# A change to a kernel

A Trainium2 kernel in Tile for eight cores. Each change is traced through the code before it is run; then its result is given, and at the end why.

## The inputs

From the reference program:

~~~python
D_MODEL = 1024
BATCH = 1
SEQ = 512
DEPTH = 1
N_META = 16
CHUNK = 128
PAD = CHUNK - N_META
RET_HEADS = 4
RET_DK = D_MODEL // RET_HEADS
RET_DV = 2 * RET_DK
SB_HEADS = D_MODEL // 64
SB_DH = 64
D_FF = -(-8 * D_MODEL // (3 * 256)) * 256
ROPE_BASE = 10000.0
NORM_EPS = 1e-6
GN_EPS = 1e-5
PROJ_SPLIT = (
    RET_HEADS * RET_DK,
    RET_HEADS * RET_DK,
    RET_HEADS * RET_DV,
    RET_HEADS * RET_DV,
    SB_HEADS * SB_DH,
    SB_HEADS * SB_DH,
    SB_HEADS * SB_DH,
    D_MODEL,
    D_MODEL,
)
PROJ_WIDTH = sum(PROJ_SPLIT)
kernel_name = "hybrid_retention_stickbreaking_block"
_drawn_inputs = setup_float32
def setup_float32(seed: int = 0) -> dict:
    key = jax.random.key(0)
    ks = jax.random.split(key, 12)
    f32 = jnp.float32
    nrm = lambda k, shape, fan: jax.random.normal(k, shape, f32) * (fan ** -0.5)
    gain = lambda k: 1.0 + 0.02 * jax.random.normal(k, (DEPTH, D_MODEL), f32)
    return {
        "x": jax.random.normal(ks[0], (BATCH, SEQ, D_MODEL), f32),
        "meta_tokens": jax.random.normal(ks[1], (N_META, D_MODEL), f32),
        "w_in": nrm(ks[2], (DEPTH, D_MODEL, PROJ_WIDTH), D_MODEL),
        "w_ret_out": nrm(ks[3], (DEPTH, RET_HEADS * RET_DV, D_MODEL), RET_HEADS * RET_DV),
        "w_sb_out": nrm(ks[4], (DEPTH, SB_HEADS * SB_DH, D_MODEL), SB_HEADS * SB_DH),
        "w_out": nrm(ks[5], (DEPTH, D_MODEL, D_MODEL), D_MODEL),
        "w_ffn_in": nrm(ks[6], (DEPTH, D_MODEL, 2 * D_FF), D_MODEL),
        "w_ffn_out": nrm(ks[7], (DEPTH, D_FF, D_MODEL), D_FF),
        "norm_mix_pre": gain(ks[8]),
        "norm_mix_post": gain(ks[9]),
        "norm_ffn_pre": gain(ks[10]),
        "norm_ffn_post": gain(ks[11]),
    }
def setup_float32(seed=0):
    import zlib
    import numpy as np
    out = dict(_drawn_inputs(seed))
    spreads = {}
    factors = {'norm_mix_post': 3.466, 'norm_ffn_pre': 3.518, 'norm_ffn_post': 4.904}
    for name, (base, spread) in spreads.items():
        noise = np.random.default_rng([zlib.crc32(name.encode()), seed]).standard_normal(out[name].shape)
        drawn = base * np.exp(spread * noise) if base else spread * noise
        out[name] = __import__('jax').numpy.asarray(drawn.astype(out[name].dtype))
    for name, factor in factors.items():
        out[name] = (out[name] * factor).astype(out[name].dtype)
    return out
def setup_inputs():
    return {k: jnp.asarray(v).astype(jnp.bfloat16) for k, v in setup_float32(0).items()}
~~~

## The kernel

This version passes the check below. Parts that the changes do not touch are left out, as marked.

~~~python
import numpy as np
import ml_dtypes
from concourse import mybir, bass
from concourse.libnrt import PhysicalAddress, get_dma_mask_from_physical, logical_to_physical_core_id
AF = mybir.ActivationFunctionType
ALU = mybir.AluOpType
BF = mybir.dt.bfloat16
F32 = mybir.dt.float32
ALL = [list(range(8))]
NEG = -1.0e30
def input_shard_spec():
    return {}
def _tables():
    bf = ml_dtypes.bfloat16
    half = 128
    inv = 10000.0 ** (-np.arange(half, dtype=np.float64) / half)
    pos = np.concatenate([np.arange(512) + 16, np.arange(16)]).astype(np.float64)
    ang = inv[:, None] * pos[None, :]
    rot = np.concatenate([np.cos(ang), np.sin(ang)], axis=1)
    decay = np.zeros((4, 128, 1024))
    s = np.arange(128)[:, None].astype(np.float64)
    t = np.arange(512)[None, :].astype(np.float64)
    for h in range(4):
        lg = np.log1p(-(2.0 ** (-5.0 - h)))
        decay[h, :, :512] = np.where(t >= s, np.exp(lg * np.maximum(t - s, 0)), 0.0) / 16.0
        decay[h, :16, 512:] = np.exp(lg * (16 + t - s[:16])) / 16.0
    i = np.arange(128)
    ident = np.eye(128)
    tri = -(i[:, None] >= i[None, :]).astype(np.float64)
    ones = -np.ones((128, 128))
    mask = np.where(i[:, None] >= i[None, :], NEG, 0.0)
    quad = (i[:, None] % 32 == i[None, :] % 32).astype(np.float64)
    sel = np.zeros((128, 256))
    for a in range(2):
        for q in range(4):
            sel[4 * a + q, 128 * a + 32 * q:128 * a + 32 * q + 32] = 1.0
    pair = (i[:, None] % 64 == i[None, :] % 64).astype(np.float64)
    seg = lambda n: np.concatenate([np.full((n, 16), v) for v in (1, 0, 2, 0)], axis=1)
    trim = np.zeros((128, 64))
    trim[0:16, 0:16] = trim[32:48, 32:48] = tri[:16, :16]
    mats = np.concatenate([ident, tri, ones, mask, trim, -1.0 * (seg(128) == 1), -1.0 * (seg(128) == 2), np.zeros((128, 64)), quad, sel], axis=1)
    return rot.astype(bf), decay.astype(bf), mats.astype(bf)
def kernel(tc, ins, outs):
    nc = tc.nc
    rot_np, decay_np, mats_np = _tables()
    rot_d = nc.inline_tensor(rot_np, name="rot_tab")
    decay_d = nc.inline_tensor(decay_np, name="decay_tab")
    mats_d = nc.inline_tensor(mats_np, name="mats_tab")
    pid = nc.sync.partition_id()
    head = pid // 2
    x, meta = ins["x"], ins["meta_tokens"]
    w_in = ins["w_in"]
    import contextlib
    with contextlib.ExitStack() as es:
        es.enter_context(tc.manual_schedule(engines={mybir.EngineType.PE, mybir.EngineType.Activation, mybir.EngineType.DVE, mybir.EngineType.Pool, mybir.EngineType.SP}))
        pool = es.enter_context(tc.sbuf_pool(name="sb", bufs=1))
        ps = es.enter_context(tc.psum_pool(name="ps", bufs=8))
        tags = {"scr": "kq", "xown": "xm", "th": "w_sq", "yc": "w_sk", "sgo": "w_sv", "kraw": "td", "sbr": "ysT", "gt": "td",
                "h2T": "wz", "tg": "xm", "xs": "t0", "xbuf": "t0", "h2allB": "t4", "w_qk": "t4", "w_fo1": "w_ro", "w_fo2": "w_so", "scr2": "hnT", "w_f": "spaT", "rallA": "t6", "rallB": "t7",
                "r1": "t6", "r2": "t7", "actA": "r3", "krc": "tb", "qrc": "tb", "krs": "tc", "qrs": "tc", "ysnd": "rot",
                "diag": "tb", "trawA": "skT", "trawB": "grawA", "rbA": "tc", "rbB": "qr"}
        def T(shape, dt, name):
            return pool.tile(shape, dt, name=name, tag=tags.get(name, name))
        def P(shape=(128, 512), dt=F32):
            return ps.tile(list(shape), dt, name="bank", tag="bank")
        load = nc.sync.dma_start
        def after(ld, other):
            tc.add_manual_dep(ld.ins, other.ins.name, mybir.DependencyInfo(mybir.DependencyClass.Sync, mybir.DependencyReason.DATA), reason="load after exchange")
        mats = T([128, 9, 128], BF, "mats")
        xs = T([128, 4, 1024], BF, "xs")
        load(out=xs[:, 0, :], in_=x[0, 0:128, :])
        nc.scalar.dma_start(out=mats[:, 0, :], in_=mats_d[:, 0:128])
        for c in range(1, 4):
            load(out=xs[:, c, :], in_=x[0, 128 * c:128 * (c + 1), :])
        gcol = T([16, 128], BF, "gcol")
        nc.scalar.dma_start(out=gcol[0:8, :], in_=ins["norm_mix_pre"][0, :].rearrange("(k p) -> k p", p=128))
        nc.scalar.dma_start(out=gcol[8:16, :], in_=ins["norm_ffn_pre"][0, :].rearrange("(k p) -> k p", p=128))
        xm = T([16, 1024], BF, "xm")
        ident, tri, nones, mask = (mats[:, i, :] for i in range(4))
        qsel = [mats[:8, 7 + a, :] for a in range(2)]
        trim = mats[:64, 4, 0:64]
        nonem = (mats[:, 4, 64:128], mats[:, 5, 0:64])
        def wload(name, col0, n, mult):
            t = T([128, 8, n], BF, name)
            load(out=t[:], in_=w_in[0, :, bass.ds(mult * n + col0, n)].rearrange("(k p) c -> p k c", p=128))
            return t
        w_sq = T([128, 8, 128], BF, "w_sq")
        for a in range(2):
            load(out=w_sq[:, 4 * a:4 * a + 4, :], in_=w_in[0, 512 * a:512 * a + 512, bass.ds(pid * 128 + 6144, 128)].rearrange("(k p) c -> p k c", p=128))
        load(out=xm[:], in_=meta[:, :])
        w_sk = wload("w_sk", 7168, 128, pid)
        load(out=mats[:, 1:9, :], in_=mats_d[:, 128:1152].rearrange("p (a b) -> p a b", a=8))
        w_sv = wload("w_sv", 8192, 128, pid)
        w_qk = T([128, 8, 256], BF, "w_qk")
        load(out=w_qk[:], in_=w_in[0, :, bass.ds((pid + 1) % 2 * 1024 + head * 256, 256)].rearrange("(k p) c -> p k c", p=128))
        rot = T([128, 2, 528], BF, "rot")
        load(out=rot[:], in_=rot_d[:, :].rearrange("p (a t) -> p a t", a=2))
        w_rv = wload("w_rv", 2048, 256, pid)
        dec = T([128, 2, 512], BF, "dec")
        nc.gpsimd.memset(dec[:, 1, :], 0.0)
        load(out=dec[:, 0, :], in_=decay_d[bass.ds(head, 1), :, 0:512].rearrange("o p t -> p (o t)"))
        load(out=dec[:16, 1, :], in_=decay_d[bass.ds(head, 1), 0:16, 512:1024].rearrange("o p t -> p (o t)"))
        w_rg = wload("w_rg", 4096, 256, pid)
        w_g = T([128, 8, 256], BF, "w_g")
        load(out=w_g[:], in_=w_in[0, :, bass.ds(pid % 2 * 1024 + pid // 2 * 256 + 9216, 256)].rearrange("(k p) c -> p k c", p=128))
        xo = T([128, 2, 256], BF, "xo")
        gmf = T([128, 2, 256], BF, "gmf")
        gmp, gfp = gmf[:, 0, :], gmf[:, 1, :]
        for q in range(4):
            c = slice(256 * q, 256 * q + 256)
            load(out=xo[32 * q:32 * q + 32], in_=x[0].rearrange("(a s) c -> s a c", a=2)[bass.ds(pid * 32, 32), :, c])
        grow = T([8, 256], BF, "grow")
        for i, g in enumerate(("norm_mix_post", "norm_ffn_post")):
            load(out=grow[4 * i:4 * i + 4, :], in_=ins[g][0, :].rearrange("(q c) -> q c", q=4))
        wz = T([128, 512], BF, "wz")
        nc.vector.memset(wz[:], 0.0)
        def warm(n):
            b = P()
            for i in range(n):
                nc.tensor.matmul(b[:], lhsT=wz[:, 0:128], rhs=wz[:], start=i == 0, stop=i == n - 1)
        warm(8)
        nhalf = T([128, 8], F32, "nhalf")
        nc.gpsimd.memset(nhalf[:], -0.5)
        hnT = T([128, 8, 528], BF, "hnT")
        junk = T([128, 1024], BF, "junk")
        junk2 = T([128, 1024], BF, "junk2")
        gpf = T([128, 16], F32, "gpf")
        tiny = T([128, 1], F32, "tiny")
        nc.gpsimd.memset(tiny[:], 0.0)
        nc.scalar.activation(tiny[:], tiny[:], AF.Softplus)
        ssq = T([128, 5], F32, "ssq")
        nc.gpsimd.memset(ssq[:], 1.0)
        pts = [P((128, 2, 512), BF) for _ in range(4)]
        def square(eng, src, p, c):
            if eng == "a":
                nc.scalar.activation(junk[:p], src, AF.Square, accum_out=ssq[:p, c:c + 1])
            else:
                nc.vector.scalar_tensor_tensor(junk2[:p], src, 1.0, src, op0=ALU.mult, op1=ALU.mult, accum_out=ssq[:p, c:c + 1])
        ptg = P((128, 16), BF)
        gpre, gffn = gpf[:, 0:8], gpf[:, 8:16]
        for c in range(4):
            if c == 3:
                nc.tensor.transpose(ptg[:], gcol[:], ident[:16, :16])
                nc.vector.tensor_copy(gpf[:], ptg[:])
            for k in range(8):
                nc.tensor.transpose(pts[k // 2][:, k % 2, 128 * c:128 * c + 128], xs[:, c, 128 * k:128 * k + 128], ident)
        square("a", xs[:, 0, :], 128, 0)
        korder = (2, 0, 3, 1, 6, 4, 7, 5)
        for k in korder:
            if k in (0, 1, 4):
                nc.scalar.activation(hnT[:, k, 0:512], pts[k // 2][:, k % 2, :], AF.Copy, scale=gpf[:, k:k + 1])
            else:
                nc.vector.tensor_scalar(hnT[:, k, 0:512], pts[k // 2][:, k % 2, :], gpf[:, k:k + 1], None, op0=ALU.mult)
        square("d", xs[:, 1, :], 128, 1)
        square("a", xs[:, 2, :], 128, 2)
        square("a", xm[:], 16, 4)
        quadm = T([128, 128], F32, "quadm")
        nc.gpsimd.tensor_copy(quadm[:], mats[:, 6, :])
        ms5 = T([128, 5], F32, "ms5")
        rs5 = T([128, 5], F32, "rs5")
        rsq = T([128, 5], F32, "rsq")
        def rest_of_norms():
            ptm = P((128, 8, 16), BF)
            for k in range(8):
                nc.tensor.transpose(ptm[:, k, :], xm[:, 128 * k:128 * k + 128], ident[:16, :16])
            nc.vector.tensor_tensor(hnT[:, :, 512:528], ptm[:], gpre.unsqueeze(2).to_broadcast([128, 8, 16]), op=ALU.mult)
            square("d", xs[:, 3, :], 128, 3)
            nc.vector.tensor_scalar(ms5[:], ssq[:], 1.0 / 1024, 1e-6, op0=ALU.mult, op1=ALU.add)
            nc.gpsimd.tensor_tensor(rs5[:], ms5[:], nhalf[:, 0:5], op=ALU.pow)
        def projT(w, lo, with_meta=False, ks=range(8)):
            b = P()
            for k in ks:
                nc.tensor.matmul(b[:], lhsT=w[:, k, lo:lo + 128], rhs=hnT[:, k, 0:512], start=k == ks[0], stop=k == ks[-1])
            m = None
            if with_meta:
                m = P((128, 16))
                for k in range(8):
                    nc.tensor.matmul(m[:], lhsT=w[:, k, lo:lo + 128], rhs=hnT[:, k, 512:528], start=k == 0, stop=k == 7)
            return b, m
        def vproj(w, n):
            b = P((128, 512 // n, n))
            for c in range(4):
                for k in range(8):
                    nc.tensor.matmul(b[:, c, :], lhsT=hnT[:, k, 128 * c:128 * c + 128], rhs=w[:, k, :], start=k == 0, stop=k == 7)
            return b
        def meta_T(w, lo, m):
            for k in range(8):
                nc.tensor.matmul(m, lhsT=w[:, k, lo:lo + 128], rhs=hnT[:, k, 512:528], start=k == 0, stop=k == 7)
        def halfproj(w, a, es=(0, 1), b=None, ks=range(8)):
            b = P((128, 2, 256)) if b is None else b
            for e in es:
                for k in ks:
                    nc.tensor.matmul(b[:, e, :], lhsT=w[:, k, 128 * e:128 * e + 128], rhs=hnT[:, k, 256 * a:256 * a + 256], start=k == 0, stop=k == 7)
            return b
        sent = {}
        def exchange(cc, n, dst, src, **pattern):
            sent[n] = cc, cc.remote_dma_broadcast_einops(dst, src, remote_sem=cc.sems[int(n[1:])], **pattern), dst
            return cc.last_trigger
        def receive(*ns):
            for n in ns:
                cc, i, dst = sent[n]
                cc.wait_inc(cc.sems[int(n[1:])], i, acquire=[dst])
# ... lines 203 to 264 left out
        def phys(arm, r):
            return logical_to_physical_core_id(arm.logical - arm.logical % 8 + r, arm.node_id_4, trn_type="TRN2")
        def send(cc, n, arm, r, src, dst):
            pd = phys(arm, r)
            mask = get_dma_mask_from_physical(arm.pa.phys, pd)
            pa = PhysicalAddress.from_phys(pd)
            cc.remote_dma_fused([bass.RemoteDMATransfer(dma_engine_mask=mask, src=bass.Src(src), dst=bass.Dst(dst, rid=pa.rid, pnc=pa.pnc, write_sem=cc.sems[n].sem))])
        def lanes(arm, r, to):
            return bin(get_dma_mask_from_physical(phys(arm, r), phys(arm, to))).count("1")
# ... lines 274 to 280 left out
        w_fo = [T([128, 8, 1024], BF, "w_fo0")]
        wf = ins["w_ffn_out"][0].rearrange("(r q) c -> q r c", q=352)
        def rows(t, src, k0, n=4):
            return load(out=t[:, k0:k0 + n, :], in_=src[0, 128 * k0:128 * (k0 + n), :].rearrange("(k p) c -> p k c", p=128))
        vpid = nc.vector.partition_id()
        def kq_select():
            nc.vector.tensor_copy(kr[:, :, 0:528], kq[:, bass.ds(vpid % 2, 1), :].rearrange("p o (a t) -> p (o a) t", a=2))
            nc.vector.tensor_copy(qr[:], kq[:, bass.ds((vpid + 1) % 2, 1), :].rearrange("p o (a t) -> p (o a) t", a=2)[:, :, 0:512])
        def q0(j):
            return max(j - 1, 0) * 128
        def nrow(j):
            return 16 if j == 0 else 128
        banks = [[(0, 1, 0)], [(1, 1, 0)], [(0, 2, 0), (0, 4, 384)], [(1, 2, 0), (1, 4, 384)], [(0, 3, 0)], [(1, 3, 0)]]
        where = {(h, j): (i, lo) for i, bk in enumerate(banks) for h, j, lo in bk}
# ... lines 295 to 297 left out
        def view(t, h, j, lo, hi):
            i, c = where[h, j]
            return t[:, i, c + lo - q0(j):c + hi - q0(j)]
        def zmm(group, tiles, final):
            todo = [(t, e) for t, i in zip(tiles, group) for e in banks[i]]
            todo.sort(key=lambda te: te[1][2])
            for t, (h, j, lo) in todo:
                n = 512 - q0(j)
                k0 = 128 * (j - 1)
                nc.tensor.matmul(t[:, lo:lo + n], lhsT=skT[64 * h:64 * h + 64, k0:k0 + 128], rhs=sqT[64 * h:64 * h + 64, q0(j):512], start=lo == 0, stop=False)
            for t, (h, j, lo) in todo:
                nc.tensor.matmul(t[:, lo:lo + 128], lhsT=ident, rhs=mask, start=False, stop=final and (lo > 0 or j != 2))
        def soft(group):
            tiles = [P() for _ in group]
            zmm(group, tiles, True)
            for t, i in zip(tiles, group):
                nc.scalar.activation(sp[:, i, 0:wide[i]], t[:, 0:wide[i]], AF.Softplus)
        def zmeta(stop):
            t = P()
            nc.tensor.matmul(t[:64, :], lhsT=skm[:], rhs=sqT[:], start=True, stop=stop)
            return t
        soft((0, 1, 2, 3, 4, 5))
        t = zmeta(True)
        nc.scalar.activation(sp[:64, 6, :], t[:64, :], AF.Softplus)
        nc.scalar.activation(tiny[:], tiny[:], AF.Exp)
        r3 = T([128, 2, 512], BF, "r3")
        r2 = T([128, 2, 512], BF, "r2")
        r1 = T([128, 2, 512], BF, "r1")
        for h in range(2):
            for dst, j, src in ((r3, 3, None), (r2, 2, r3), (r1, 1, r2)):
                a0, a1 = q0(j), q0(j) + 128
                nc.vector.tensor_copy(dst[:, h, a0:a1], view(sp, h, j, a0, a1))
                other = view(sp, h, 4, 384, 512) if src is None else src[:, h, a1:512]
                nc.vector.tensor_tensor(dst[:, h, a1:512], view(sp, h, j, a1, 512), other, op=ALU.add)
        def attn(group):
            tiles = [P() for _ in group]
            zmm(group, tiles, False)
            for t, i in zip(tiles, group):
                for h, j, lo in banks[i]:
                    n = 512 - q0(j)
                    nc.tensor.matmul(t[:, lo:lo + n], lhsT=tri, rhs=sp[:, i, lo:lo + n], start=False, stop=j == 4)
                    if j < 4:
                        src, t0 = {1: (r2, 128), 2: (r3, 256), 3: (None, 384)}[j]
                        rhs = view(sp, h, 4, 384, 512) if src is None else src[:, h, t0:512]
                        nc.tensor.matmul(t[:, lo + t0 - q0(j):lo + n], lhsT=nones, rhs=rhs, start=False, stop=j != 2)
                nc.scalar.activation(aT[:, i, 0:wide[i]], t[:, 0:wide[i]], AF.Exp)
        def attn_meta():
            t = zmeta(False)
            nc.tensor.matmul(t[:64, :], lhsT=trim, rhs=sp[:64, 6, :], start=False, stop=False)
            for h in range(2):
                nc.tensor.matmul(t[:64, :], lhsT=nonem[h], rhs=r1[:, h, :], start=False, stop=h == 1)
            nc.scalar.activation(aT[:64, 6, :], t[:64, :], AF.Exp)
        marks = {}
        mso, rso, rsh, r2n, sso2, csum = (T([128, 2], F32, n) for n in ("mso", "rso", "rsh", "r2n", "sso2", "csum"))
        def own_norm():
            for a in range(2):
                nc.vector.scalar_tensor_tensor(junk2[:, 0:256], xo[:, a, :], 1.0, xo[:, a, :], op0=ALU.mult, op1=ALU.mult, accum_out=sso2[:, a:a + 1])
            bo = P((128, 2))
            nc.tensor.matmul(bo[:], lhsT=quadm[:], rhs=sso2[:], start=True, stop=True)
            nc.vector.tensor_scalar(csum[:], bo[:], 1024e-6, None, op0=ALU.add)
            nc.vector.tensor_scalar(mso[:], csum[:], 1.0 / 1024, None, op0=ALU.mult)
            nc.gpsimd.tensor_tensor(rso[:], mso[:], nhalf[:, 0:2], op=ALU.pow)
            nc.vector.tensor_scalar(rsh[:], rso[:], 0.5, None, op0=ALU.mult)
            nc.vector.scalar_tensor_tensor(r2n[:], rso[:], -1.0 / 512, rso[:], op0=ALU.mult, op1=ALU.mult)
        def own_rows():
            bgain = P((128, 2, 256))
            for a in range(2):
                nc.tensor.matmul(bgain[:, a, :], lhsT=qsel[a], rhs=grow[:], start=True, stop=True)
            nc.scalar.activation(gmf[:], bgain[:], AF.Copy)
        rv = T([128, 5, 256], BF, "rv")
        nc.gpsimd.memset(rv[:, 0, :], 0.0)
        rvm = T([128, 2, 16], BF, "rvm")
        def rv_meta():
            m = P((128, 2, 16))
            for e in range(2):
                meta_T(w_rv, 128 * e, m[:, e, :])
            nc.scalar.activation(rvm[:], m[:], AF.Copy)
        def rv_meta_T():
            t = P((16, 256), BF)
            for e in range(2):
                nc.tensor.transpose(t[:, 128 * e:128 * e + 128], rvm[:, e, :], ident)
            nc.scalar.activation(rv[:16, 0, :], t[:], AF.Copy)
        def rv_mm(b, c, ks=range(8)):
            for k in ks:
                nc.tensor.matmul(b[:, c % 2, :], lhsT=hnT[:, k, 128 * c:128 * c + 128], rhs=w_rv[:, k, :], start=k == 0, stop=k == 7)
        def rv_copy(a, b):
            nc.scalar.activation(rv[:, 1 + 2 * a:3 + 2 * a, :], b[:], AF.Copy)
        graw = [T([128, 2, 256], BF, "graw" + n) for n in "AB"]
        th = T([128, 2, 512], BF, "th")
        sgo = T([128, 2, 512], BF, "sgo")
        rsh_b = lambda a: rsb[:, 256 * a:256 * a + 256].unsqueeze(1).to_broadcast([128, 2, 256])
        def gate_send(a, b):
            marks['g', a] = nc.vector.tensor_tensor(graw[a][:], b[:], rsh_b(a), op=ALU.mult)
            return exchange(*((cc2, "b8") if a else (cc1, "a0")), gall[a][:], own2(graw[a][:]), **A2A)
        tg = T([128, 2, 512], BF, "tg")
        def gate_own(a):
            g = gall[a][:].rearrange("p r e f -> p (r e f)")
            nc.scalar.activation(tg[:, a, :], g, AF.Tanh, scale=0.5)
        def gate_own2(a):
            nc.vector.scalar_tensor_tensor(sgo[:, a, :], tg[:, a, :], 1.0, gall[a][:].rearrange("p r e f -> p (r e f)"), op0=ALU.add, op1=ALU.mult)
        traw = [T([128, 2, 256], BF, "traw" + n) for n in "AB"]
        gt = T([128, 2, 256], F32, "gt")
        def merge_gate(a, b):
            nc.vector.tensor_tensor(gt[:], b[:], rsh_b(a), op=ALU.mult)
            marks["t", a] = nc.scalar.activation(traw[a][:], gt[:], AF.Tanh, scale=0.5)
            return exchange(*((cc2, "b7") if a else (cc1, "a2")), tall[a][:], own2(traw[a][:]), **A2A)
        sc = T([128, 5, 512], BF, "sc")
# ... lines 405 to 407 left out
        def scores_mm(a):
            for part in parts[a]:
                bank = P()
                lo = 0
                for j, t0, t1 in part:
                    k0 = 512 if j == 0 else 128 * (j - 1)
                    for i in range(2):
                        nc.tensor.matmul(bank[:, lo:lo + t1 - t0], lhsT=kr[:, i, k0:k0 + 128], rhs=qr[:, i, t0:t1], start=i == 0, stop=i == 1)
                    lo += t1 - t0
                yield part, bank
        def scores(a, banks):
            for part, bank in banks:
                lo = 0
                for j, t0, t1 in part:
                    n = t1 - t0
                    d = dec[:, 1, t0:t1] if j == 0 else dec[:, 0, t0 - q0(j):t1 - q0(j)]
                    marks['s', a] = nc.vector.scalar_tensor_tensor(sc[:, j, t0:t1], bank[:, lo:lo + n], rsq[:, (j + 4) % 5:(j + 4) % 5 + 1], d, op0=ALU.mult, op1=ALU.mult)
                    lo += n
        def ret_out(a):
            bank = P((128, 2, 256))
            js = [(j, t0, t1) for part in parts[a] for j, t0, t1 in part]
            for e in range(2):
                for j, t0, t1 in js:
                    nc.tensor.matmul(bank[:, e, t0 - 256 * a:t1 - 256 * a], lhsT=rv[:, j, 128 * e:128 * e + 128], rhs=sc[:, j, t0:t1], start=j == 0, stop=j == js[-1][0])
            marks['y', a] = nc.scalar.activation(ysnd[:, a], bank[:], AF.Copy)
            return exchange(*((cc2, "b6") if a else (cc1, "a3")), yall[a][:], own2(ysnd[:, a]), **A2A)
        yc = T([128, 2, 512], BF, "yc")
        uT = T([128, 2, 16, 32], BF, "uT")
        v4 = T([128, 2], F32, "v4")
        rs1 = T([128, 2], F32, "rs1")
        rsm = T([128, 2, 4], F32, "rsm")
        mask4 = T([128, 4], F32, "mask4")
        nc.vector.tensor_reduce(mask4[:], ident.rearrange("p (h f) -> p h f", h=4), op=ALU.add, axis=mybir.AxisListType.X)
        rs4 = T([128, 2, 4], F32, "rs4")
        diag = T([128, 2, 4, 128], BF, "diag")
        def mean(a):
            b = P((128, 4, 32))
            yv = yall[a][:].rearrange("p (h r) e f -> p h (r e) f", r=2)
            for i in range(4):
                nc.tensor.matmul(b[:], lhsT=nones, rhs=yv[:, :, i, :], start=i == 0, stop=i == 3)
            return b
        def center(a, b):
            yv = yall[a][:].rearrange("p (h r) e f -> p h (r e) f", r=2)
            sq = th[:, a, :].rearrange("p (i h f) -> p h i f", i=4, h=4)
            for h in range(4):
                y = yc[:, a, 128 * h:128 * h + 128].rearrange("p (i f) -> p i f", i=4)
                nc.vector.scalar_tensor_tensor(y, b[:, h:h + 1, :].to_broadcast([128, 4, 32]), 1.0 / 512, yv[:, h], op0=ALU.mult, op1=ALU.add)
                nc.scalar.activation(sq[:, h], y, AF.Square)
            if a == 0:
                gate_own2(a)
            nc.vector.tensor_tensor(uT[:, a].rearrange("p k f -> p (k f)"), yc[:, a, :], sgo[:, a, :], op=ALU.mult)
        def deviation(a):
            b = P((128, 1))
            for i in range(4):
                nc.tensor.matmul(b[:], lhsT=th[:, a, 128 * i:128 * i + 128], rhs=nones[:, 0:1], start=i == 0, stop=i == 3)
            nc.vector.tensor_scalar(v4[:, a:a + 1], b[:], r2n[:, a:a + 1], 1e-5, op0=ALU.mult, op1=ALU.add)
            nc.gpsimd.tensor_tensor(rs1[:, a:a + 1], v4[:, a:a + 1], nhalf[:, 0:1], op=ALU.pow)
        def diagonals(a):
            nc.vector.tensor_scalar(rsm[:, a, :], mask4[:], rs1[:, a:a + 1], rsh[:, a:a + 1], op0=ALU.mult, op1=ALU.mult)
            b = P((128, 4))
            nc.tensor.matmul(b[:], lhsT=quadm[:], rhs=rsm[:, a, :], start=True, stop=True)
            nc.vector.tensor_copy(rs4[:, a, :], b[:])
            for h in range(2):
                nc.vector.tensor_scalar(diag[:, a, h, :], ident, rs4[:, a, h:h + 1], None, op0=ALU.mult)
                nc.scalar.activation(diag[:, a, 2 + h, :], ident, AF.Copy, scale=rs4[:, a, 2 + h:3 + h])
        def ro(a, between=None):
            rb = T([128, 4, 256], BF, "rb" + "AB"[a])
            for g in range(2):
                b = P((128, 2, 256))
                for k in range(8 * g, 8 * g + 8):
                    if k == 6 and between:
                        between()
                    for q in range(4):
                        nc.tensor.matmul(b[32 * q:32 * q + 32, k // 4 % 2, :], lhsT=uT[:, a, k, :], rhs=w_ro[:, k, 256 * q:256 * q + 256],
                                         start=k % 4 == 0, stop=k % 4 == 3, tile_position=(0, 32 * q))
                marks['rb', a] = nc.scalar.activation(rb[:, 2 * g:2 * g + 2, :], b[:], AF.Copy)
            return rb
        sbr = T([128, 2, 256], BF, "sbr")
        def sb_out(a):
            b = P((128, 256))
            for k in range(8):
                for q in range(4):
                    nc.tensor.matmul(b[32 * q:32 * q + 32, :], lhsT=ysall[:, k, a, :], rhs=w_so[:, k, 256 * q:256 * q + 256], start=k == 0, stop=k == 7, tile_position=(0, 32 * q))
            nc.scalar.activation(sbr[:, a, :], b[:], AF.Copy)
        def gated(dst, gate, a, pt):
            for j in range(2):
                nc.vector.scalar_tensor_tensor(dst.rearrange("p (q j) t -> p j q t", j=2)[:, j], tall[a][:, gate:8:2, j, :], 1.0,
                                               pt[:, j, :].rearrange("p (q t) -> p q t", q=4), op0=ALU.add, op1=ALU.mult)
        def scr_k(i):
            return scr[:, i, :].rearrange("p (k t) -> p k t", t=32)
        def sb_T(a):
            pt = P((128, 2, 128), BF)
            for j in range(2):
                nc.tensor.transpose(pt[:, j, :], sbr[:, a, 128 * j:128 * j + 128], ident)
            return pt
        def ro_T(a, rb):
            pt = P((128, 2, 128))
            for j in range(2):
                for h in range(4):
                    nc.tensor.matmul(pt[:, j, :], lhsT=rb[:, h, 128 * j:128 * j + 128], rhs=diag[:, a, h, :], start=h == 0, stop=h == 3)
            return pt
        def merge(a, pr, pb):
            gated(scr_k(a), 1, a, pb)
            gated(scr_k(2 + a), 0, a, pr)
            nc.vector.tensor_tensor(scr_k(4 + a), scr_k(2 + a), scr_k(a), op=ALU.add)
            return scr_k(4 + a)
        def wo(mT):
            b = P((128, 256))
            for k in range(8):
                for q in range(4):
                    nc.tensor.matmul(b[32 * q:32 * q + 32, :], lhsT=mT[:, k, :], rhs=w_o[:, k, 256 * q:256 * q + 256], start=k == 0, stop=k == 7, tile_position=(0, 32 * q))
            return b
        class Half:
            def __init__(self, a):
                self.a, self.n = a, "AB"[a]
                self.st = T([128, 3], F32, "st" + self.n)
                self.tmp = T([128, 256], F32, "tmp" + self.n)
                self.h1 = T([128, 256], F32, "h1" + self.n)
                self.sm = [T([128, 1], F32, f"sm{i}{self.n}") for i in range(7)]
            def sums(self, b):
                nc.vector.tensor_tensor(self.tmp[:], b[:], gmp, op=ALU.mult)
                nc.scalar.activation(junk[:, 0:256], b[:], AF.Square, accum_out=self.st[:, 0:1])
                nc.scalar.activation(junk[:, 256:512], self.tmp[:], AF.Square, accum_out=self.st[:, 1:2])
                nc.vector.scalar_tensor_tensor(junk2[:, 0:256], self.tmp[:], 2.0, xo[:, self.a, :], op0=ALU.mult, op1=ALU.mult, accum_out=self.st[:, 2:3])
            def quad(self):
                self.q = P((128, 3))
                nc.tensor.matmul(self.q[:], lhsT=quadm[:], rhs=self.st[:], start=True, stop=True)
            def rstd(self):
                nc.vector.tensor_scalar(self.sm[0][:], self.q[:, 0:1], 1.0 / 1024, 4e-6, op0=ALU.mult, op1=ALU.add)
                nc.gpsimd.tensor_tensor(self.sm[1][:], self.sm[0][:], nhalf[:, 0:1], op=ALU.pow)
            def second(self):
                rs = self.sm[1][:, 0:1]
                nc.vector.tensor_copy(self.sm[6][:], self.q[:, 2:3])
                nc.vector.scalar_tensor_tensor(self.sm[2][:], self.q[:, 1:2], rs, self.sm[6][:], op0=ALU.mult, op1=ALU.add)
                nc.vector.scalar_tensor_tensor(self.sm[3][:], self.sm[2][:], rs, csum[:, self.a:self.a + 1], op0=ALU.mult, op1=ALU.add)
                nc.vector.tensor_scalar(self.sm[4][:], self.sm[3][:], 1.0 / 1024, 1e-6, op0=ALU.mult, op1=ALU.max)
                nc.gpsimd.tensor_tensor(self.sm[5][:], self.sm[4][:], nhalf[:, 0:1], op=ALU.pow)
                nc.vector.scalar_tensor_tensor(self.h1[:], self.tmp[:], rs, xo[:, self.a, :], op0=ALU.mult, op1=ALU.add)
            def normed(self):
                self.hn = scr[:, 6 + self.a, :]
                nc.vector.tensor_scalar(self.hn, self.h1[:], self.sm[5][:, 0:1], None, op0=ALU.mult)
            def spread(self):
                pt = P((128, 2, 128), BF)
                for j in range(2):
                    nc.tensor.transpose(pt[:, j, :], self.hn[:, 128 * j:128 * j + 128], ident)
                h2T = h2Ts[:, self.a, :].rearrange("p (k t) -> p k t", t=32)
                for j in range(2):
                    d = nc.vector.tensor_tensor(h2T.rearrange("p (q j) t -> p j q t", j=2)[:, j], pt[:, j, :].rearrange("p (q t) -> p q t", q=4),
                                            gffn.rearrange("p (q j) -> p j q", j=2)[:, j].unsqueeze(2).to_broadcast([128, 4, 32]), op=ALU.mult)
                marks['h', self.a] = d
                return exchange(cc2, f"b{self.a}", h2all[self.a], h2T, repeat="R p k f -> S p R k f")
            def ffn_mm(self, b3, ws=(0, 1), ks=range(8)):
                first = ws[0] == 0 and ks[0] == 0
                if b3 == 0 and first:
                    self.act = T([128, 3, 256], BF, "act" + self.n)
                    self.tha, self.sa = scr2[:, 4 + 3 * self.a:7 + 3 * self.a, :], scr2[:, 10 + 3 * self.a:13 + 3 * self.a, :]
                    nc.gpsimd.memset(self.act[96:128, 2, :], 0.0)
                n = 128 if b3 < 2 else 96
                if first:
# ... lines 567 to 572 left out
            def ffn_act(self, b3):
                self.act_1(b3)
                return self.act_2(b3)
            def act_1(self, b3):
                n, b = (128 if b3 < 2 else 96), self.banks[b3]
                nc.scalar.activation(self.tha[:n, b3, :], b[:n, 0, :], AF.Tanh, scale=0.5)
                nc.vector.scalar_tensor_tensor(self.sa[:n, b3, :], self.tha[:n, b3, :], 1.0, b[:n, 0, :], op0=ALU.add, op1=ALU.mult)
            def act_2(self, b3):
                n, b = (128 if b3 < 2 else 96), self.banks.pop(b3)
                marks['act', self.a, b3] = nc.vector.tensor_tensor(self.act[:n, b3, :], self.sa[:n, b3, :], b[:n, 1, :], op=ALU.mult)
                av = self.act[:, b3, :].rearrange("p (s f) -> p s f", s=8)
                return exchange(cc2, f"b{(2, 9, 11)[b3] + self.a}", aall[self.a][b3], av, rearrange="R p S f -> S p R f")
            def ffn_out(self, b3s):
                if 0 in b3s:
                    self.fo = P((128, 256))
                for b3 in b3s:
                    n = 128 if b3 < 2 else 96
                    for r in range(8):
                        for q in range(4):
                            nc.tensor.matmul(self.fo[32 * q:32 * q + 32, :], lhsT=aall[self.a][b3][:n, r, :], rhs=w_fo[b3][:n, r, 256 * q:256 * q + 256],
                                             start=r == 0 and b3 == 0, stop=r == 7 and b3 == 2, tile_position=(0, 32 * q))
            def last_sums(self):
                nc.scalar.activation(junk[:, 0:256], self.fo[:], AF.Square, accum_out=self.st[:, 0:1])
                nc.vector.tensor_tensor(self.tmp[:], self.fo[:], gfp, op=ALU.mult)
            def last(self):
                self.q = P((128, 1))
                nc.tensor.matmul(self.q[:], lhsT=quadm[:], rhs=self.st[:, 0:1], start=True, stop=True)
                self.rstd()
                own = rall[self.a]
                nc.vector.scalar_tensor_tensor(own[:, 0, :], self.tmp[:], self.sm[1][:, 0:1], self.h1[:], op0=ALU.mult, op1=ALU.add)
                for arm in tc.SwitchCoreId([mybir.EngineType.Pool]):
                    me = arm.logical % 8
                    if me:
                        send(cc2, 4 + self.a, arm, 0, own[:, 0, :], own[:, me, :])
                    else:
                        cc2.wait_inc(cc2.sems[4 + self.a], sum(lanes(arm, r, 0) for r in range(1, 8)), acquire=[own[:, 1:8, :]])
            def store(self, other=None):
                ov = outs[0][0].rearrange("(a r t) (q c) -> a q t r c", a=2, t=32, q=4)[self.a]
                for q in range(4):
                    d = load(out=ov[q], in_=rall[self.a][32 * q:32 * q + 32, :, :])
                    if other is not None:
                        after(d, other)
        gA = gate_send(0, halfproj(w_rg, 0))
        wro = ins["w_ret_out"]
        rows(w_ro, wro, 0)
        rows(w_ro, wro, 4)
        after(rows(w_ro, wro, 8), rotated)
        after(rows(w_ro, wro, 12), marks['g', 0])
        rv_meta()
        b = P((128, 2, 256))
# ... lines 623 to 627 left out
        scores(0, list(scores_mm(0)))
        w_so_l = lambda k, n, m: after(rows(w_so, ins["w_sb_out"], k, n), m)
        w_o_l = lambda k, n, m: after(rows(w_o, ins["w_out"], k, n), m)
        w_so_l(0, 2, marks['s', 0])
        attn((0, 1, 2, 3))
        yA = ret_out(0)
        w_so_l(2, 2, marks['y', 0])
        w_so_l(4, 4, marks['y', 0])
        attn((4, 5))
        attn_meta()
# ... lines 638 to 649 left out
        ysT = T([128, 2, 256], BF, "ysT")
        marks['ys'] = nc.vector.tensor_copy(ysT[:].rearrange("p a t -> p (a t)"), yb[:])
        ys_sent = exchange(cc1, "a4", ysall[:], own2(ysT[:]), **A2A)
        w_o_l(0, 2, marks['ys'])
        tA = merge_gate(0, halfproj(w_g, 0))
        w_f = T([128, 2, 8, 352], BF, "w_f")
        w_fa, w_fb = w_f[:, 0], w_f[:, 1]
        wfl = lambda w, c: load(out=w, in_=ins["w_ffn_in"][0, :, bass.ds(pid * 352 + c, 352)].rearrange("(k p) c -> p k c", p=128))
        w_o_l(2, 2, marks['t', 0])
        w_o_l(4, 4, marks['t', 0])
        deviation(0)
        rbA = ro(0)
        after(wfl(w_fa, 0), marks['rb', 0])
        receive("a4", "a2")
        cm1.__exit__(None, None, None)
        sb_out(0)
        diagonals(0)
        scr = T([128, 8, 256], BF, "scr")
        scores(1, list(scores_mm(1)))
        after(wfl(w_fb, 2816), marks['s', 1])
        pbA = sb_T(0)
        prA = ro_T(0, rbA)
        xbuf = T([128, 3584], BF, "xbuf")
        part = lambda lo, n, r: xbuf[:, lo:lo + n].rearrange(r, r=8, f=32)
        h2all = [part(0, 2048, "p (r k f) -> p r k f"), T([128, 8, 8, 32], BF, "h2allB")[:]]
        aall = [[part(2048 + 768 * a + 256 * i, 256, "p (r f) -> p r f") for i in range(3)] for a in range(2)]
        rall = [T([128, 8, 256], BF, "rall" + n)[:] for n in "AB"]
        for t in rall:
            nc.gpsimd.memset(t[:, 1:8, :], 0.0)
        cm2 = tc.collective(replica_groups=ALL, shared_outs=h2all + [t for p in aall for t in p] + rall + [yall[1][:], tall[1][:], gall[1][:]], sems=13)
        cc2 = cm2.__enter__()
        mA = merge(0, prA, pbA)
        b = P((128, 2, 256))
        rv_mm(b, 2)
        rv_mm(b, 3)
        rv_copy(1, b)
        gb_ = halfproj(w_rg, 1, (0,))
        wA = wo(mA)
        A, B = Half(0), Half(1)
        A.sums(wA)
        halfproj(w_rg, 1, (1,), gb_, range(4))
        A.quad()
        halfproj(w_rg, 1, (1,), gb_, range(4, 8))
        A.rstd()
        gB = gate_send(1, gb_)
        yB = ret_out(1)
        after(load(out=w_fo[0][:, 0:2, :], in_=wf[0:128, 0:2, :]), marks['y', 1])
        A.second()
        b = halfproj(w_g, 1, (0,))
        A.normed()
        receive("b8")
        gate_own(1)
        gate_own2(1)
        halfproj(w_g, 1, (1,), b, range(4))
        h2Ts = T([128, 2, 256], BF, "h2T")
        hA = A.spread()
        after(load(out=w_fo[0][:, 2:5, :], in_=wf[0:128, 2:5, :]), marks['h', 0])
        halfproj(w_g, 1, (1,), b, range(4, 8))
        receive("b6")
        yc_bank = mean(1)
        center(1, yc_bank)
        sb_out(1)
        tB = merge_gate(1, b)
        rbB = ro(1, lambda: deviation(1))
        after(load(out=w_fo[0][:, 5:8, :], in_=wf[0:128, 5:8, :]), marks['t', 1])
        diagonals(1)
        scr2 = T([128, 16, 256], BF, "scr2")
        receive("b0")
        A.ffn_mm(0, (0,), range(4))
        pbB = sb_T(1)
        prB = ro_T(1, rbB)
        A.ffn_mm(0, (0,), range(4, 8))
        A.ffn_mm(0, (1,), range(4))
        receive("b7")
        mB = merge(1, prB, pbB)
        wB = wo(mB)
# ... lines 726 to 729 left out
        A.ffn_mm(1, (1,), range(1))
        B.quad()
        A.ffn_mm(1, (1,), range(1, 8))
        A.ffn_mm(2)
        B.rstd()
        B.second()
        A.act_1(1)
        B.normed()
        A.act_2(1)
        w_fo.append(T([128, 8, 1024], BF, "w_fo1"))
        w_fo.append(T([128, 8, 1024], BF, "w_fo2"))
        wfo = lambda i, r0, n, k, m=4: load(out=w_fo[i][:n, k:k + m], in_=wf[r0:r0 + n, k:k + m])
        wfo(1, 128, 128, 0)
        wfo(1, 128, 128, 4, 2)
        after(wfo(1, 128, 128, 6, 2), marks['act', 0, 0])
        hB = B.spread()
        after(wfo(2, 256, 96, 0, 2), marks['h', 1])
        wfo(2, 256, 96, 2, 2)
        wfo(2, 256, 96, 4)
        receive("b2")
        A.ffn_out((0,))
        A.ffn_act(2)
        receive("b9")
        A.ffn_out((1,))
        receive("b1")
        for b3 in range(3):
            B.ffn_mm(b3)
            B.ffn_act(b3)
        receive("b11")
        A.ffn_out((2,))
        A.last_sums()
        receive("b3", "b10")
        B.ffn_out(range(2))
        A.last()
        receive("b12")
        B.ffn_out((2,))
        B.last_sums()
        B.last()
        cm2.__exit__(None, None, None)
        for arm in tc.SwitchCoreId([mybir.EngineType.SP]):
            if arm.logical % 8 == 0:
                A.store()
                B.store()
~~~

## The check

Each version is built for the chip and then run in the instruction-level simulator with its race detector on. The run must end, and the outputs must be finite and agree with the reference within bounds. A version can fail by a data race, a semaphore race, a deadlock, NaN or inf, wrong values, a read of memory that it has not written, or a refusal by the build. The simulator fills memory that was never written with NaN and refuses most reads of bytes that still belong to an earlier tile. Tile gives a tile its slot at its first write; tiles of one tag take their slots in the order in which the code first writes them, while other ready work may be reordered; a deadlock over slots is found when the kernel is built. The race detector takes semaphore waits and drains, with what follows from them, as order. Queue order serves between TensorE's matmuls and transposes, except in the row-tile case below; on another engine it does not order a compute instruction's write after an earlier compute instruction's read, whatever the distance. It also counts as data races, when nothing orders them, two engines on one PSUM bank and 32-partition quadrant, reads included; two matmuls from different row tiles of one tiling mode into one bank and quadrant; and two Pool instructions in which different Q7 cores both read or both write the same 16 partitions, the cores being counted from each operand's start partition. A wait on an engine's compute instruction covers its earlier compute instructions. Most reads of SBUF or PSUM bytes last written under another tensor's name are refused, padding included.

## Change 1, to the kernel above

~~~diff
--- before.py
+++ after.py
@@ -7,7 +7,7 @@
 BF = mybir.dt.bfloat16
 F32 = mybir.dt.float32
 ALL = [list(range(8))]
-NEG = -1.0e30
+FAR = 1.0e30
 def input_shard_spec():
     return {}
 def _tables():
@@ -27,18 +27,11 @@
     i = np.arange(128)
     ident = np.eye(128)
     tri = -(i[:, None] >= i[None, :]).astype(np.float64)
-    ones = -np.ones((128, 128))
-    mask = np.where(i[:, None] >= i[None, :], NEG, 0.0)
-    quad = (i[:, None] % 32 == i[None, :] % 32).astype(np.float64)
     sel = np.zeros((128, 256))
     for a in range(2):
         for q in range(4):
             sel[4 * a + q, 128 * a + 32 * q:128 * a + 32 * q + 32] = 1.0
-    pair = (i[:, None] % 64 == i[None, :] % 64).astype(np.float64)
-    seg = lambda n: np.concatenate([np.full((n, 16), v) for v in (1, 0, 2, 0)], axis=1)
-    trim = np.zeros((128, 64))
-    trim[0:16, 0:16] = trim[32:48, 32:48] = tri[:16, :16]
-    mats = np.concatenate([ident, tri, ones, mask, trim, -1.0 * (seg(128) == 1), -1.0 * (seg(128) == 2), np.zeros((128, 64)), quad, sel], axis=1)
+    mats = np.concatenate([ident, tri, sel], axis=1)
     return rot.astype(bf), decay.astype(bf), mats.astype(bf)
 def kernel(tc, ins, outs):
     nc = tc.nc
@@ -69,7 +62,7 @@
         mats = T([128, 9, 128], BF, "mats")
         xs = T([128, 4, 1024], BF, "xs")
         load(out=xs[:, 0, :], in_=x[0, 0:128, :])
-        nc.scalar.dma_start(out=mats[:, 0, :], in_=mats_d[:, 0:128])
+        nc.scalar.dma_start(out=mats[:, 0:2, :], in_=mats_d[:, 0:256].rearrange("p (a b) -> p a b", a=2))
         for c in range(1, 4):
             load(out=xs[:, c, :], in_=x[0, 128 * c:128 * (c + 1), :])
         gcol = T([16, 128], BF, "gcol")
@@ -89,7 +82,7 @@
             load(out=w_sq[:, 4 * a:4 * a + 4, :], in_=w_in[0, 512 * a:512 * a + 512, bass.ds(pid * 128 + 6144, 128)].rearrange("(k p) c -> p k c", p=128))
         load(out=xm[:], in_=meta[:, :])
         w_sk = wload("w_sk", 7168, 128, pid)
-        load(out=mats[:, 1:9, :], in_=mats_d[:, 128:1152].rearrange("p (a b) -> p a b", a=8))
+        load(out=mats[:8, 7:9, :], in_=mats_d[:8, 256:512].rearrange("p (a b) -> p a b", a=2))
         w_sv = wload("w_sv", 8192, 128, pid)
         w_qk = T([128, 8, 256], BF, "w_qk")
         load(out=w_qk[:], in_=w_in[0, :, bass.ds((pid + 1) % 2 * 1024 + head * 256, 256)].rearrange("(k p) c -> p k c", p=128))
@@ -118,6 +111,18 @@
             b = P()
             for i in range(n):
                 nc.tensor.matmul(b[:], lhsT=wz[:, 0:128], rhs=wz[:], start=i == 0, stop=i == n - 1)
+        mflat = mats[:].rearrange("p a b -> p (a b)")
+        nc.gpsimd.memset(nones, -1.0)
+        nc.gpsimd.memset(mflat[:, 512:704], 0.0)
+        nc.gpsimd.memset(mflat[:, 576:592], -1.0)
+        nc.gpsimd.memset(mflat[:, 672:688], -1.0)
+        for i in (0, 32):
+            nc.gpsimd.tensor_copy(mats[i:i + 16, 4, i:i + 16], mats[i:i + 16, 1, i:i + 16])
+        quadm = T([128, 128], F32, "quadm")
+        quad1 = T([128, 32], F32, "quad1")
+        nc.vector.tensor_reduce(quad1[:], ident.rearrange("p (b f) -> p f b", b=4), op=ALU.add, axis=mybir.AxisListType.X)
+        nc.vector.tensor_copy(quadm[:].rearrange("p (b f) -> p b f", b=4), quad1[:].unsqueeze(1).to_broadcast([128, 4, 32]))
+        nc.vector.tensor_scalar(mask, tri, FAR, None, op0=ALU.mult)
         warm(8)
         nhalf = T([128, 8], F32, "nhalf")
         nc.gpsimd.memset(nhalf[:], -0.5)
@@ -154,8 +159,6 @@
         square("d", xs[:, 1, :], 128, 1)
         square("a", xs[:, 2, :], 128, 2)
         square("a", xm[:], 16, 4)
-        quadm = T([128, 128], F32, "quadm")
-        nc.gpsimd.tensor_copy(quadm[:], mats[:, 6, :])
         ms5 = T([128, 5], F32, "ms5")
         rs5 = T([128, 5], F32, "rs5")
         rsq = T([128, 5], F32, "rsq")
@@ -359,11 +362,13 @@
             nc.gpsimd.tensor_tensor(rso[:], mso[:], nhalf[:, 0:2], op=ALU.pow)
             nc.vector.tensor_scalar(rsh[:], rso[:], 0.5, None, op0=ALU.mult)
             nc.vector.scalar_tensor_tensor(r2n[:], rso[:], -1.0 / 512, rso[:], op0=ALU.mult, op1=ALU.mult)
+        epsq = T([128, 1], F32, "epsq")
+        nc.gpsimd.memset(epsq[:], 4096e-6)
         def own_rows():
             bgain = P((128, 2, 256))
             for a in range(2):
                 nc.tensor.matmul(bgain[:, a, :], lhsT=qsel[a], rhs=grow[:], start=True, stop=True)
-            nc.scalar.activation(gmf[:], bgain[:], AF.Copy)
+            nc.scalar.activation(gmf[:], bgain[:], AF.Copy, scale=32.0)
         rv = T([128, 5, 256], BF, "rv")
         nc.gpsimd.memset(rv[:, 0, :], 0.0)
         rvm = T([128, 2, 16], BF, "rvm")
@@ -423,11 +428,13 @@
                     d = dec[:, 1, t0:t1] if j == 0 else dec[:, 0, t0 - q0(j):t1 - q0(j)]
                     marks['s', a] = nc.vector.scalar_tensor_tensor(sc[:, j, t0:t1], bank[:, lo:lo + n], rsq[:, (j + 4) % 5:(j + 4) % 5 + 1], d, op0=ALU.mult, op1=ALU.mult)
                     lo += n
-        def ret_out(a):
+        def ret_out(a, between=None):
             bank = P((128, 2, 256))
             js = [(j, t0, t1) for part in parts[a] for j, t0, t1 in part]
             for e in range(2):
                 for j, t0, t1 in js:
+                    if between and (e, j) == (1, 3):
+                        between()
                     nc.tensor.matmul(bank[:, e, t0 - 256 * a:t1 - 256 * a], lhsT=rv[:, j, 128 * e:128 * e + 128], rhs=sc[:, j, t0:t1], start=j == 0, stop=j == js[-1][0])
             marks['y', a] = nc.scalar.activation(ysnd[:, a], bank[:], AF.Copy)
             return exchange(*((cc2, "b6") if a else (cc1, "a3")), yall[a][:], own2(ysnd[:, a]), **A2A)
@@ -533,7 +540,7 @@
                 self.q = P((128, 3))
                 nc.tensor.matmul(self.q[:], lhsT=quadm[:], rhs=self.st[:], start=True, stop=True)
             def rstd(self):
-                nc.vector.tensor_scalar(self.sm[0][:], self.q[:, 0:1], 1.0 / 1024, 4e-6, op0=ALU.mult, op1=ALU.add)
+                nc.vector.tensor_scalar(self.sm[0][:], self.q[:, 0:1], 4096e-6, None, op0=ALU.add)
                 nc.gpsimd.tensor_tensor(self.sm[1][:], self.sm[0][:], nhalf[:, 0:1], op=ALU.pow)
             def second(self):
                 rs = self.sm[1][:, 0:1]
@@ -597,7 +604,8 @@
             def last(self):
                 self.q = P((128, 1))
                 nc.tensor.matmul(self.q[:], lhsT=quadm[:], rhs=self.st[:, 0:1], start=True, stop=True)
-                self.rstd()
+                nc.scalar.activation(self.sm[0][:], self.q[:], AF.Sqrt, bias=epsq[:])
+                nc.vector.reciprocal(self.sm[1][:], self.sm[0][:])
                 own = rall[self.a]
                 nc.vector.scalar_tensor_tensor(own[:, 0, :], self.tmp[:], self.sm[1][:, 0:1], self.h1[:], op0=ALU.mult, op1=ALU.add)
                 for arm in tc.SwitchCoreId([mybir.EngineType.Pool]):
@@ -687,26 +695,23 @@
         wA = wo(mA)
         A, B = Half(0), Half(1)
         A.sums(wA)
-        halfproj(w_rg, 1, (1,), gb_, range(4))
-        A.quad()
-        halfproj(w_rg, 1, (1,), gb_, range(4, 8))
+        yB = ret_out(1, A.quad)
+        halfproj(w_rg, 1, (1,), gb_)
         A.rstd()
-        gB = gate_send(1, gb_)
-        yB = ret_out(1)
         after(load(out=w_fo[0][:, 0:2, :], in_=wf[0:128, 0:2, :]), marks['y', 1])
         A.second()
+        gB = gate_send(1, gb_)
         b = halfproj(w_g, 1, (0,))
         A.normed()
+        h2Ts = T([128, 2, 256], BF, "h2T")
+        hA = A.spread()
+        after(load(out=w_fo[0][:, 2:5, :], in_=wf[0:128, 2:5, :]), marks['h', 0])
+        receive("b6")
+        yc_bank = mean(1)
+        halfproj(w_g, 1, (1,), b)
         receive("b8")
         gate_own(1)
         gate_own2(1)
-        halfproj(w_g, 1, (1,), b, range(4))
-        h2Ts = T([128, 2, 256], BF, "h2T")
-        hA = A.spread()
-        after(load(out=w_fo[0][:, 2:5, :], in_=wf[0:128, 2:5, :]), marks['h', 0])
-        halfproj(w_g, 1, (1,), b, range(4, 8))
-        receive("b6")
-        yc_bank = mean(1)
         center(1, yc_bank)
         sb_out(1)
         tB = merge_gate(1, b)
@@ -757,6 +762,7 @@
             B.ffn_act(b3)
         receive("b11")
         A.ffn_out((2,))
+        nc.scalar.activation(tiny[:], epsq[:], AF.Sqrt)
         A.last_sums()
         receive("b3", "b10")
         B.ffn_out(range(2))
~~~

### Trace

**Step 1. Inventory of the diff.**
- Constants: `NEG` becomes `FAR`. The table shrinks from 1152 to 512 columns: ident, tri, sel.
- DMAs: `mats[:, 0:2, :]` comes from columns 0:256, and `mats[:8, 7:9, :]` from columns 256:512.
- New Pool memsets write `nones` and `mflat` 512:704, 576:592 and 672:688. Two Pool copies start at partitions 0 and 32.
- DVE now builds `quadm`, `quad1` and `mask`. The Pool copy of slice 6 goes.
- New tile `epsq`. `gmf` is scaled by 32, and `rstd` and `last` are rescaled.
- `ret_out` gains `between`. The middle schedule moves b6, b8, b0 and the `w_g` projection. A `Sqrt` on `tiny` is added.

**Step 2. Who writes each part of `mats`?**
Slices 0 and 1 come from the scalar-queue DMA, and slice 2 from the -1 memset. The mask is `tri * 1e30`, which gives -1e30 where i >= j and -0.0 elsewhere, the same additive mask. The old first segment held -1 at 576+0..15, and 576:592 matches. The old second one held -1 at 640+32..47 = 672:688, which also matches. `nonem` reads 576:704 and `trim` reads 512:576 on 64 rows, all inside the zero memset. `qsel` reads eight rows of slices 7 and 8, and exactly those are loaded. Slice 6 and columns 704:768 are no longer written, and no printed line reads them.

**Step 3. Is `trim` the same matrix?**
For i=0, the block [0:16, 0:16] of tri goes to the same place in slice 4. For i=32, rows 32:48 and columns 32:48 of tri are again lower triangular -1. The values equal the old `tri[:16, :16]` in both places. Both operands start at the same partition, and SBUF is legal for Pool.

**Step 4. Is `quadm` the same?**
`quad1[p, f]` sums ident over p, 32b+f for b=0..3, so it is 1 exactly when p%32 == f. Repeated four times, this is the old quad. The reduce runs along the free dimension and its output is fp32. `own_norm` and `Half` read it later under the same name. `quad1` and `epsq` add about 132 bytes per partition before padding.

**Step 5. Does the factor of 32 cancel?**
Old: rs = ((q + 4096e-6)/1024)^-0.5. New: (q + 4096e-6)^-0.5 = rs/32. `tmp` is 32 times larger, so `tmp*rs` is unchanged. In `second`, q1 grows by 1024 and q2 by 32, so `sm2 = q1*rs + q2` grows by 32 and `sm2*rs` is back to the old value before `csum` is added. `last` takes Sqrt with bias `epsq` = 4096e-6, then VectorE reciprocal, giving the same rs/32 against a `gfp` scaled by 32. ScalarE may read PSUM and take a [128,1] bias, and `epsq` is written long before. The scale is a power of two, so bf16 loses nothing. The Trainium skill's ScalarE page says that a load is placed before every activation needing another set, so the `Sqrt` between Tanh and Square costs time only.

**Step 6. Does `between` disturb the accumulation in `ret_out(1)`?**
`A.quad` takes its own bank. The `parts` lines are left out. Half 1 covers queries 256:512, which need key blocks j=0..4, so (1, 3) should occur once. The e=1, j=0 start flag clears bits but keeps the finished e=0 data. `gb_` stays live across this with e=0 complete, and its e=1 start also leaves that data. Live banks: `gb_`, the `ret_out` bank, `q`, then `b`, `pt` and the mean bank. That stays under eight.

**Step 7. Can the moved exchanges wait for ever?**
Issue order is now b6, b8, b0, and the receives are b6, b8, later b0. Every send precedes its receive on all cores, and each uses its own semaphore. `mean(1)` follows `receive("b6")`. `gate_own(1)` follows `receive("b8")`, and `gate_own2(1)` precedes `center(1)`, which reads `sgo[:, 1]`. `scr2` on the `hnT` tag is still written after the last `halfproj`. `h2Ts` on tag `wz` moves only past projections. No cycle appears.

**Step 8. Pool neighbours of the new copies.**
Pool order is: memset `nones`; memsets 512:704, 576:592, 672:688; copy i=0; copy i=32; memset `nhalf`. Cores are counted from the operand's start partition. The i=0 copy uses core 0 on partitions 0-15, as a full memset does. The i=32 copy uses core 0 on partitions 32-47, while a 128-partition memset serves 32-47 with core 2.

Is the copy ordered against those memsets? It overlaps the bytes of 512:704, which gives a dependency on that memset. It shares no byte with 672:688 (its own columns are 544:560), nor with `nhalf`. Its wait on the DMA of tri says nothing about Pool.

**Step 9. Does anything close the pair copy i=32 and `memset(nhalf)`?**
`nhalf` is a fresh tile with its own tag, so its memset has no producer to wait for. No printed line puts a wait or a drain between the two. The Trainium skill's GPSIMD page states that consecutive Pool instructions are no barrier between Q7 cores and that a core starts the next instruction once its own share is done. Core 2 has no share in the 16-partition copy, so it can begin the memset while core 0 still writes partitions 32-47. The check counts two different cores writing the same 16 partitions as a race, and its wording asks for no shared byte.

The read side is ordered. The later `rs5` pow reads all partitions, but it waits on DVE, whose `ssq` writes waited on the Pool `ssq` memset, and that covers the copy. Only the write side stays open.

**Step 10. How firm is this?**
The removed `quadm` copy started at partition 0 and never mixed cores. The kernel has one other Pool write off partition 0, `act[96:128, 2, :]`. Its surroundings include receives and left-out lines, so whether it is fenced cannot be read. If the detector asks for overlapping bytes, the new pairs are harmless.

**Step 11. Weighing.**
Table contents, scaling, bank use and exchange order all hold. The one open place is the partition-32 Pool copy beside full-width memsets, met near the start of the kernel on every core. By the stated rule it should be reported as a data race. The remaining doubt is whether byte-disjoint writes count or an unseen fence lies between.

Verdict before the run: it fails with a data race (chance of passing: 42 in 100).

### Result

The version passed the check.

## Why change 1 passed

A near version was refused by the build:

~~~text
ValueError: I-2566 (InstTensorTensor): ins[0], tensor 'bank_2494', is in PSUM, which the Pool engine (nc.gpsimd) cannot read or write, and the compiler refuses it. Issue this instruction on nc.vector or nc.scalar, or give it a tensor in SBUF
~~~

From that version to this one:

~~~diff
--- before.py
+++ after.py
@@ -364,5 +364,5 @@
             nc.vector.scalar_tensor_tensor(r2n[:], rso[:], -1.0 / 512, rso[:], op0=ALU.mult, op1=ALU.mult)
         epsq = T([128, 1], F32, "epsq")
-        nc.gpsimd.memset(epsq[:], 1024e-6)
+        nc.gpsimd.memset(epsq[:], 4096e-6)
         def own_rows():
             bgain = P((128, 2, 256))
@@ -600,11 +600,11 @@
                                              start=r == 0 and b3 == 0, stop=r == 7 and b3 == 2, tile_position=(0, 32 * q))
             def last_sums(self):
-                self.q = P((128, 1))
-                nc.tensor.matmul(self.q[:], lhsT=quadm[:], rhs=epsq[:], start=True, stop=False)
                 nc.scalar.activation(junk[:, 0:256], self.fo[:], AF.Square, accum_out=self.st[:, 0:1])
                 nc.vector.tensor_tensor(self.tmp[:], self.fo[:], gfp, op=ALU.mult)
             def last(self):
-                nc.tensor.matmul(self.q[:], lhsT=quadm[:], rhs=self.st[:, 0:1], start=False, stop=True)
-                nc.gpsimd.tensor_tensor(self.sm[1][:], self.q[:, 0:1], nhalf[:, 0:1], op=ALU.pow)
+                self.q = P((128, 1))
+                nc.tensor.matmul(self.q[:], lhsT=quadm[:], rhs=self.st[:, 0:1], start=True, stop=True)
+                nc.scalar.activation(self.sm[0][:], self.q[:], AF.Sqrt, bias=epsq[:])
+                nc.vector.reciprocal(self.sm[1][:], self.sm[0][:])
                 own = rall[self.a]
                 nc.vector.scalar_tensor_tensor(own[:, 0, :], self.tmp[:], self.sm[1][:, 0:1], self.h1[:], op0=ALU.mult, op1=ALU.add)
@@ -763,4 +763,5 @@
         receive("b11")
         A.ffn_out((2,))
+        nc.scalar.activation(tiny[:], epsq[:], AF.Sqrt)
         A.last_sums()
         receive("b3", "b10")
~~~

The easiest place to break is the last norm, computed from a PSUM bank. `self.q = P((128, 1))` is in PSUM. `nc.scalar.activation(self.sm[0][:], self.q[:], AF.Sqrt, bias=epsq[:])` reads it on ScalarE and writes SBUF, and `nc.vector.reciprocal` then works in SBUF. The Trainium skill's PSUM page gives ScalarE PSUM reads and GpSimd none.

The near version gave the bank to Pool: `nc.gpsimd.tensor_tensor(self.sm[1][:], self.q[:, 0:1], ...)`. The message names exactly that, `ins[0]` of an `InstTensorTensor` in PSUM.

The epsilon moved consistently. The near version summed 1024e-6 over four partitions through `quadm`; this one adds 4096e-6 as bias. With `gfp` scaled by 32, `tmp*rs` is unchanged.

The second risk is `nc.gpsimd.tensor_copy(mats[i:i + 16, 4, i:i + 16], ...)` at i=32. Core 0 writes partitions 32-47, where core 2 wrote zeros by `memset(mflat[:, 512:704], 0.0)`. Columns 544:560 lie inside, so this is a tracked write-after-write on `mats`, and Tile generates all semaphores. `memset(nhalf[:], -0.5)` writes other bytes, but the check's wording counts partitions and not bytes. The run shows that the pair was not reported. Whether an order made by Tile or the disjoint bytes cleared it is not shown.

On a chip. No chip run of this version is shown, and a pass in the simulator leaves that open.

The trace in hindsight. Step 9 read the check rightly: its wording asks for no shared byte. Its conclusion "Only the write side stays open" went too far. It rested on finding no printed wait, while Tile makes the semaphores and prints none in the kernel. Steps 10 and 11 named the doubt about disjoint bytes or an unseen fence, yet the verdict was still a data race, which the run did not report.

For the pair that does share bytes, the 512:704 memset and the i=32 copy, step 8 rightly named the two cores and then the dependency that orders them.

Step 6 listed live banks and said "under eight" without a full count of those still held. Step 7 said that `h2Ts` "moves only past projections", but it also moves ahead of `receive("b8")`, `gate_own(1)` and `gate_own2(1)`; none of these uses the `wz` tag, so its conclusion stands. Step 5 rightly placed the PSUM read on ScalarE, the fact on which the near version failed. The trace named no second fault.

To carry over. When a norm's tail is moved between engines, check the memory of each operand against its engine: a PSUM bank may go to ScalarE or VectorE, never to Pool. For a Pool write starting off partition 0, look for neighbouring Pool writes to the same 16 partitions by another core, before and after it, and for what orders them.
